# A change to a kernel

A Trainium2 kernel in raw Bass. Each change is traced through the code before it is run; then its result is given, and at the end why.

## The inputs

From the reference program:

~~~python
D_MODEL = 1024
BATCH = 1
SEQ = 256
DEPTH = 2
N_HEADS = 8
QK_NOPE_DIM = 64
QK_ROPE_DIM = 32
V_HEAD_DIM = 64
Q_LORA_RANK = 384
KV_LORA_RANK = 256
ROPE_THETA = 10000.0
Q_BLOCK = 128
CONV_CHANNELS = 512
CONV_WIDTH = 31
POOL_WINDOWS = (2, 4, 8, 16)
POOL_GROUPS = 4
POOL_CHANNELS = 512
POOL_GROUP_DIM = POOL_CHANNELS // POOL_GROUPS
N_BRANCHES = 3
D_FF = -(-8 * D_MODEL // (3 * 256)) * 256
EPS = 1e-6
IN_WIDTHS = (Q_LORA_RANK, KV_LORA_RANK, QK_ROPE_DIM, 2 * CONV_CHANNELS, POOL_CHANNELS, N_BRANCHES * D_MODEL)
D_IN = sum(IN_WIDTHS)
kernel_name = "hybrid_mla_conformer_pool_gated_block"
_drawn_inputs = setup_inputs
def setup_inputs(seed: int = 0) -> dict:
    key = jax.random.key(seed)
    ks = jax.random.split(key, 32)
    L, D = DEPTH, D_MODEL
    def dense(k, shape, fan_in):
        return jax.random.normal(k, shape, jnp.float32) * fan_in ** -0.5
    def gain(k, shape):
        return 1.0 + 0.02 * jax.random.normal(k, shape, jnp.float32)
    x = jax.random.normal(ks[0], (BATCH, SEQ, D), jnp.float32)
    offsets = jax.random.randint(ks[1], (BATCH, 1), 0, 4096, dtype=jnp.int32)
    positions = offsets + jnp.arange(SEQ, dtype=jnp.int32)[None, :]
    return {
        "x": x,
        "positions": positions,
        "mix_norm_pre": gain(ks[2], (L, D)),
        "w_in": dense(ks[3], (L, D, D_IN), D),
        "q_norm": gain(ks[4], (L, Q_LORA_RANK)),
        "w_uq": dense(ks[5], (L, Q_LORA_RANK, N_HEADS * (QK_NOPE_DIM + QK_ROPE_DIM)), Q_LORA_RANK),
        "kv_norm": gain(ks[6], (L, KV_LORA_RANK)),
        "w_uk": dense(ks[7], (L, KV_LORA_RANK, N_HEADS * QK_NOPE_DIM), KV_LORA_RANK),
        "w_uv": dense(ks[8], (L, KV_LORA_RANK, N_HEADS * V_HEAD_DIM), KV_LORA_RANK),
        "w_attn_o": dense(ks[9], (L, N_HEADS * V_HEAD_DIM, D), N_HEADS * V_HEAD_DIM),
        "conv_w": dense(ks[10], (L, CONV_WIDTH, CONV_CHANNELS), CONV_WIDTH),
        "conv_b": 0.02 * jax.random.normal(ks[11], (L, CONV_CHANNELS), jnp.float32),
        "conv_ln_g": gain(ks[12], (L, CONV_CHANNELS)),
        "conv_ln_b": 0.02 * jax.random.normal(ks[13], (L, CONV_CHANNELS), jnp.float32),
        "w_conv_o": dense(ks[14], (L, CONV_CHANNELS, D), CONV_CHANNELS),
        "pool_w": dense(ks[15], (L, POOL_GROUPS, POOL_GROUP_DIM, POOL_GROUP_DIM), POOL_GROUP_DIM),
        "pool_scale": 1.0 + 0.1 * jax.random.normal(ks[16], (L, POOL_CHANNELS), jnp.float32),
        "w_pool_o": dense(ks[17], (L, POOL_CHANNELS, D), POOL_CHANNELS),
        "w_mix_o": dense(ks[18], (L, D, D), D),
        "mix_norm_post": gain(ks[19], (L, D)),
        "ffn_norm_pre": gain(ks[20], (L, D)),
        "w_gate": dense(ks[21], (L, D, D_FF), D),
        "w_up": dense(ks[22], (L, D, D_FF), D),
        "w_down": dense(ks[23], (L, D_FF, D), D_FF),
        "ffn_norm_post": gain(ks[24], (L, D)),
    }
def setup_inputs(seed=0):
    import zlib
    import numpy as np
    out = dict(_drawn_inputs(seed))
    spreads = {}
    factors = {'q_norm': 8.0,
     'kv_norm': 8.0,
     'conv_ln_g': 12.088,
     'conv_ln_b': 21.094,
     'ffn_norm_post': 3.576,
     'pool_scale': 3.719}
    for name, (base, spread) in spreads.items():
        noise = np.random.default_rng([zlib.crc32(name.encode()), seed]).standard_normal(out[name].shape)
        drawn = base * np.exp(spread * noise) if base else spread * noise
        out[name] = __import__('jax').numpy.asarray(drawn.astype(out[name].dtype))
    for name, factor in factors.items():
        out[name] = (out[name] * factor).astype(out[name].dtype)
    return out
~~~

## The kernel

This version passes the check below. Parts that the changes do not touch are left out, as marked.

~~~python
from contextlib import ExitStack
import concourse.bass as bass
import numpy as np
from concourse import mybir
F32 = mybir.dt.float32
F32R = mybir.dt.float32r
I32 = mybir.dt.int32
ALU = mybir.AluOpType
ACT = mybir.ActivationFunctionType
AX_X = mybir.AxisListType.X
P = 128
LAYERS, SEQ, D = 2, 256, 1024
TOK = SEQ // P
KD = D // P
HEADS, NOPE, ROPE, VDIM = 8, 64, 32, 64
QK = NOPE + ROPE
HR = ROPE // 2
Q_RANK, KV_RANK = 384, 256
CONV, TAPS = 512, 31
# ... lines 20 to 22 left out
FT = D_FF // P
# ... lines 24 to 29 left out
WU = 1024
RING = 4
(U_G, U_A, U_CQ, U_CKV, U_Q, U_POOL, U_K, U_V, U_MT, U_GATE, U_POOLO, U_ATTNO, U_CONVO, U_MIX, U_FFN,
 U_LAST, U_DOWN, UNITS) = (0, 4, 8, 12, 16, 19, 23, 24, 25, 26, 50, 54, 58, 62, 70, 110, 114, 136)
# ... lines 34 to 55 left out
    before = PAIR[pair][:PAIR[pair].index(use)]
# ... lines 57 to 59 left out
    return len([u for u in upto if pair == 0 or u not in WIDE])
TP = (["X0", "X1", "X2", "X3", "HC0", "HC1", "CQ0", "CQ1", "CKV0", "CKV1", "Q0", "Q1", "Q2", "Q3", "MT0", "MT1",
       "K0", "K1", "K2", "K3", "P0", "P1", "P2", "P3", "O0", "P4", "P5", "P6", "P7", "O1",
# ... lines 63 to 69 stand in the diff
TP_FULL = (tp_fulls(T_USES - 2), tp_fulls(T_USES - 1))
M_Q, M_D, M_S, M_STAT = 0, 1, 2, 6
M_USES = 7
R_X, R_CQ, R_CKV, R_MIX, R_F, R_DOWN, NSTAT = 0, 2, 4, 6, 8, 10, 12
STAT_WIDTH = [D, D, Q_RANK, Q_RANK, KV_RANK, KV_RANK, D, D, D, D, D, D]
# ... lines 75 to 82 stand in the diff
def after_gate(i):
    half = i // 2
    if i % 2 == 0:
        return (half - 1 if 0 <= half - 1 < STEPS else None, half - 2 if 0 <= half - 2 < STEPS else None, None)
    return None, None, half - 2 if 0 <= half - 2 < STEPS else None
# ... lines 88 to 97 left out
def build(nc, W, par_d, const_d, gain_d, x_d, pos_d, out_d):
    with ExitStack() as ctx:
        def sb(name, shape, dt=F32):
            return ctx.enter_context(nc.sbuf_tensor(name, shape, dt))
        def sem(name):
            return ctx.enter_context(nc.semaphore(name))
        raw = sb("raw", [P, RING, WU])
        w_hi = sb("w_hi", [P, RING, WU], F32R)
        w_lo = sb("w_lo", [P, RING, WU], F32R)
# ... lines 107 to 109 left out
        hT_hi = sb("hT_hi", [P, FT, SEQ], F32R)
        hT_lo = sb("hT_lo", [P, FT, SEQ], F32R)
# ... lines 112 to 115 left out
        hc = sb("hc", [P, TOK, CONV])
        sg = sb("sg", [P, TOK, 512])
        u_sb = sb("u_sb", [P, TOK, 512])
# ... lines 119 to 122 left out
        gates = sb("gates", [P, TOK, 3 * D])
# ... lines 124 to 126 left out
        ident_r = sb("ident_r", [P, P], F32R)
        mask_r = sb("mask_r", [P, SEQ], F32R)
# ... lines 129 to 138 left out
        half = sb("half", [P, 1])
# ... lines 140 to 143 left out
        q_sb, k_sb = qk[:, 0], qk[:, 1]
        qk_flat = qk[:, :, :, :].rearrange("p a t n -> p (a t n)")
        probs = qk_flat[:, 0:1024].rearrange("p (b i n) -> p b i n", b=2, i=2)
# ... lines 147 to 152 stand in the diff
        hid = u_sb
        ident = const[:, K_ID:K_ID + P]
        ones = const[:, K_ONE:K_ONE + P]
        mask = const[:, K_MASK:K_MASK + P]
        acc = ctx.enter_context(nc.psum_tensor("acc", [P, 4, 512], F32))
        tp = ctx.enter_context(nc.psum_tensor("tp", [P, 2, 512], F32))
        misc = ctx.enter_context(nc.psum_tensor("misc", [P, 2, 512], F32))
        raw_in = [sem(f"raw_in{s}") for s in range(RING)]
        hi_done = sem("hi_done")
        lo_done = sem("lo_done")
        pool_lo = sem("pool_lo")
        unit_used = sem("unit_used")
        full = [sem(f"full{b}") for b in range(2)]
        free = [sem(f"free{b}") for b in range(4)]
        tp_full = [sem(f"tp_full{b}") for b in range(2)]
        tp_free = [sem(f"tp_free{b}") for b in range(2)]
        tp_hi = sem("tp_hi")
# ... lines 170 to 176 stand in the diff
        setup = sem("setup")
        ang_ready = sem("ang_ready")
        tables = sem("tables")
        half_set = sem("half_set")
        rhalf_done = sem("rhalf_done")
        mask_in = sem("mask_in")
# ... lines 183 to 214 left out
        def tokens(t):
            return slice(t * P, (t + 1) * P)
        def split3(ap, a):
            return ap.rearrange("p (a b) -> p a b", a=a)
        def f(ap):
            return ap.bitcast(F32)
        def lo_ready(eng, g):
            eng.wait_ge(pool_lo if on_pool(g) else lo_done, lo_count(g))
        def acc_full(eng, l, b, use):
# ... lines 224 to 228 left out
            else:
                eng.wait_ge(unit_used, l * UNITS + LAST_UNIT[pair][use] + 1)
        def acc_freed(eng, l, b, use):
            eng.wait_ge(free[b], l * FREED + freed(b // 2, use) + 1)
        def tp_filled(eng, l, n):
            if TP[n] == "MT1":
                eng.wait_ge(unit_used, l * UNITS + U_MT + 1)
            else:
                eng.wait_ge(tp_full[n % 2], l * TP_FULL[n % 2] + tp_fulls(n))
        def tp_emptied(eng, l, n):
            eng.wait_ge(tp_free[n % 2], l * (T_USES // 2) + n // 2 + 1)
        def hi_stored(eng, l, n):
            eng.wait_ge(tp_hi, l * len(HI_OF) + HI_OF.index(TP[n]) + 1)
        def misc_emptied(eng, l, b, use):
            eng.wait_ge(misc_free[b], l * M_USES + use + 1)
# ... lines 244 to 248 left out
        def _(sp):
            sp.dma_start(x[:, 0, :], x_d[0:P, :]).then_inc(x_in[0], 16)
            sp.dma_start(const[:, 0:K_ONE], const_d[:, 0:K_ONE]).then_inc(const_in, 16)
            sp.dma_start(par[:, :, :], par_d).then_inc(const_in, 16)
            sp.dma_start(pos_i[:, :], pos_d).then_inc(const_in, 16)
# ... lines 254 to 260 stand in the diff
                if l or n:
                    sp.wait_ge(yg_done, l * 8 + n * 4)
                sp.dma_start(gain[:, :], gain_d[l * 2 + n:l * 2 + n + 1, :].to_broadcast((P, D))
                             ).then_inc(gain_in, 16)
            for l in range(LAYERS):
                for u in range(UNITS):
                    load(l, u, unit_width(u))
# ... lines 268 to 271 left out
            for t in range(TOK):
                for h in range(2):
                    sp.wait_ge(x_ready[t], 4 * (LAYERS - 1) + 3 + h)
                    k = slice(512 * h, 512 * (h + 1))
                    sp.dma_start(out_d[t * P:(t + 1) * P, k], x[:, t, k]).then_inc(stored, 16)
            sp.wait_ge(stored, 16 * 2 * TOK)
        @block.tensor
        def _(pe):
            def mm3(out, a_hi, a_lo, b_hi, b_lo, start, stop):
                pe.matmul(out, a_hi, b_hi, start=start, stop=False)
                pe.matmul(out, a_hi, b_lo, start=False, stop=False)
                return pe.matmul(out, a_lo, b_hi, start=False, stop=stop)
            XT, HT = (xT_hi, xT_lo), (hT_hi, hT_lo)
            def tok_mm(g, t, kts, width, banks, srcT, first, last):
                s_hi, s_lo = srcT
                s = g % RING
                for i, kt in enumerate(kts):
                    for j, b in enumerate(banks):
                        c = (i * len(banks) + j) * width
                        mm = mm3(b, s_hi[:, kt, tokens(t)], s_lo[:, kt, tokens(t)],
# ... lines 292 to 294 left out
            for l in range(LAYERS):
# ... lines 296 to 306 left out
                def tp_wait(n):
                    if l * (T_USES // 2) + n // 2:
                        pe.wait_ge(tp_free[n % 2], l * (T_USES // 2) + n // 2)
                def misc_wait(b, use):
                    if l * M_USES + use:
                        pe.wait_ge(misc_free[b], l * M_USES + use)
                def col_group(u0, n, per, width, pair, use, srcT, kt0=0, beside=None, after=None, mid=None):
                    for i in range(n):
                        if beside:
                            beside(i)
                        unit_ready(u0 + i)
                        for t in range(TOK):
                            b = 2 * pair + t
                            if i == 0:
                                bank_free(b, use)
                            if t == 1 and i == n - 1 and mid:
                                mid()
                            kts = [kt0 + i * per + k for k in range(per)]
                            mm = tok_mm(base + u0 + i, t, kts, width, [acc[:, b, 0:width]], srcT,
                                        kt0, kt0 + n * per - 1)
                            if t == 1:
                                mm.then_inc(unit_used, 1)
                            elif i == n - 1:
                                mm.then_inc(full[pair], 1)
                        if after:
                            after(i)
                def transposes(n, blocks):
                    b = n % 2
                    tp_wait(n)
                    for i, (src, rows) in enumerate(blocks):
                        mm = pe.transpose(tp[0:rows, b, i * P:(i + 1) * P], src, ident)
                    mm.then_inc(tp_full[b], 1)
                def x_transposes(l, name, t):
                    for h in range(2):
# ... lines 341 to 346 left out
                        if n // 2:
                            pe.wait_ge(tp_free[b], n // 2)
                        for k in range(4):
                            mm = pe.transpose(tp[:, b, k * P:(k + 1) * P],
                                              x[:, t, (4 * h + k) * P:(4 * h + k + 1) * P], ident)
                        mm.then_inc(tp_full[b], 1)
                def first_group(u0, name, use):
                    for t in range(TOK):
# ... lines 355 to 357 left out
                        for i in range(4):
# ... lines 359 to 362 left out
                            mm = tok_mm(base + u0 + i, t, [2 * i, 2 * i + 1], 512, [acc[:, t, :]], XT, 0, KD - 1)
                            if t == 1:
                                mm.then_inc(unit_used, 1)
                            elif i == 3:
                                mm.then_inc(full[0], 1)
                def wide_group(u0, n, use, srcT, waits, ahead=None):
                    def one(i, t):
# ... lines 370 to 372 left out
                        mm = tok_mm(base + u0 + i, t, [i], 512, [acc[:, 2 * t, :], acc[:, 2 * t + 1, :]],
                                    srcT, 0, n - 1)
                        if t == 1:
                            mm.then_inc(unit_used, 1)
                        elif i == n - 1:
                            mm.then_inc(full[0], 1)
# ... lines 379 to 387 left out
                if l == 0:
                    x_transposes(0, "X", 0)
# ... lines 390 to 396 stand in the diff
                col_group(U_CQ, 4, 2, Q_RANK, 0, "CQ", XT, beside=hc_transposes)
                def cq_transposes(i):
                    if i == 2:
                        for t in range(TOK):
                            acc_freed(pe, l, t, "CQ")
                            transposes(TPN["CQ0"] + t, [(cq[:, t, c * P:(c + 1) * P], P) for c in range(3)])
                col_group(U_CKV, 4, 2, CKV_W, 1, "CKV", XT, beside=cq_transposes)
                for i in range(3):
                    unit_ready(U_Q + i)
                    for t in range(TOK):
# ... lines 407 to 410 left out
                        mm = tok_mm(base + U_Q + i, t, [i], 384, [acc[:, t, 0:384], misc[:, t, 0:384]], HT, 0, 2)
                        if t == 1:
                            mm.then_inc(unit_used, 1)
                        elif i == 2:
                            mm.then_inc(full[0], 1)
# ... lines 416 to 431 left out
                if l == 0:
                    pe.wait_ge(late_in, 16)
                for h in range(2):
                    misc_wait(h, M_D)
                    for g in range(2 * h, 2 * h + 2):
# ... lines 437 to 440 left out
                        mm = pe.matmul(misc[:, h, c + P:c + SEQ], u_sb[:, 1, g * P:(g + 1) * P],
                                       band[:, SEQ:BANDW], start=False, stop=True)
                    mm.then_inc(misc_full[h], 1)
                q_transposes(1)
                col_group(U_V, 1, 2, 512, 1, "V", HT, kt0=H_CKV)
                unit_ready(U_MT)
                for h in range(2):
                    misc_emptied(pe, l, h, M_D)
                    n = TPN["MT0"] + h
# ... lines 450 to 458 stand in the diff
                    if hh == 0:
                        pe.wait_ge(k_roped, l + 1)
                        pe.wait_ge(k_nope, l * TOK + (t + 1))
                    transposes(TPN["K0"] + n, [(k_sb[:, t, h * QK:(h + 1) * QK], QK)
                                               for h in range(4 * hh, 4 * hh + 4)])
                def scores(n):
                    hp, t = n // 2, n % 2
                    keys = (t + 1) * P
                    if n == 0 or n == 4:
                        for k in range(2):
                            tp_emptied(pe, l, TPN["K0"] + n // 2 + k)
                    if l == 0 and n == 0:
                        pe.wait_ge(mask_in, 1)
                    misc_wait(n % 2, M_S + n // 2)
                    pe.matmul(split3(misc[:, n % 2, 0:2 * keys], 2), ident_r[:, :],
                              mask_r[:, SEQ - keys:SEQ].unsqueeze(1).to_broadcast((P, 2, keys)),
# ... lines 475 to 484 stand in the diff
                    pe.wait_ge(exp_done, l * STEPS + (n + 1))
                    transposes(TPN[f"P{n}"], [(probs[:, n % 2, i, k * P:(k + 1) * P], P)
                                              for i in range(2) for k in range(t + 1)])
                def weighted_values(n):
                    hp, t = n // 2, n % 2
                    tp_emptied(pe, l, TPN[f"P{n}"])
                    for i in range(2):
                        h = 2 * hp + i
                        for k in range(t + 1):
                            mm = pe.matmul(misc[:, n % 2, i * VDIM:(i + 1) * VDIM],
                                           pT[:, n % 2, i * (t + 1) + k, :],
                                           v_sb[:, k, h * VDIM:(h + 1) * VDIM], start=k == 0, stop=k == t)
                    mm.then_inc(pv_done, 1)
# ... lines 498 to 523 left out
                def norm_variance():
                    pe.wait_ge(csum_done, l * 4 + 4)
                    misc_wait(1, M_STAT)
                    for t in range(TOK):
                        mm = pe.matmul(misc[:, 1, t:t + 1], csum[:, 1, tokens(t)], ones[:, 0:1],
                                       start=True, stop=True)
                    mm.then_inc(misc_full[1], 1)
                def norm_spread():
                    pe.wait_ge(diag_done, l * TOK + TOK)
                    pe.matmul(misc[:, 1, 0:SEQ], ones, diag[:, :], start=True, stop=True
                              ).then_inc(spread, 1)
                def pool_beside(i):
# ... lines 536 to 547 stand in the diff
                def merged_transposes(h):
                    for t in range(TOK):
                        pe.wait_ge(merged, l * 4 + (2 * h + t + 1))
# ... lines 551 to 558 stand in the diff
                col_group(U_CONVO + 2, 2, 2, 512, 1, "CONVO", HT, kt0=H_CONV, mid=lambda: merged_transposes(0))
                def mix_waits(i):
                    if i == 2:
                        merged_transposes(1)
                    if i % 4 == 0:
                        tp_emptied(pe, l, TPN["M0"] + i // 2)
                        tp_emptied(pe, l, TPN["M0"] + i // 2 + 1)
# ... lines 566 to 585 left out
                wide_group(U_DOWN, FT, "DOWN", HT, down_waits,
                           (lambda: x_transposes(l + 1, "X", 0)) if l + 1 < LAYERS else None)
        @block.scalar
        def _(act):
            act.dma_start(x[:, 1, :], x_d[P:2 * P, :]).then_inc(x_in[1], 16)
            act.preload_act_table(ACT.Sigmoid)
            for l in range(LAYERS):
# ... lines 593 to 599 stand in the diff
                    for first, end, col in unit_scales(u) or [(0, width, None)]:
                        by = 1.0 if col is None else par[:, l, col:col + 1]
                        ins = act.activation(w_hi[:, s, first:end], raw[:, s, first:end], ACT.Copy, scale=by)
                    ins.then_inc(hi_done, 1)
                def his(first, last):
                    for u in range(first, last):
                        hi(u)
# ... lines 607 to 622 left out
                def hi_T(name, dst, by=1.0):
                    n = TPN[name]
                    tp_filled(act, l, n)
                    w = dst.shape[1] * dst.shape[2]
                    act.activation(dst, split3(tp[0:dst.shape[0], n % 2, 0:w], dst.shape[1]), ACT.Copy, scale=by
                                   ).then_inc(tp_hi, 1)
# ... lines 629 to 659 left out
                his(4, 6)
                bank(0, "G")
                act.activation(sg[:, 0, :], acc[:, 0, :], ACT.Sigmoid, scale=stat(R_X)).then_inc(free[0], 1)
# ... lines 663 to 670 stand in the diff
                    n = TPN["HC0"] + t
# ... lines 672 to 678 stand in the diff
                                   scale=rstd(l, R_X + t)).then_inc(free[t], 1)
                his(16, 17)
                for t in range(TOK):
                    acc_freed(act, l, t, "CQ")
                    square(R_CQ + t, cq[:, t, 0:Q_RANK])
                for t in range(TOK):
                    hi_T(f"CQ{t}", hT_hi[:, H_CQ:H_CQ + 3, tokens(t)])
                his(17, 20)
                for t in range(TOK):
                    bank(2 + t, "CKV")
                    act.activation(cq[:, t, Q_RANK:Q_RANK + CKV_W], acc[:, 2 + t, 0:CKV_W], ACT.Copy,
                                   scale=rstd(l, R_X + t)).then_inc(free[2 + t], 1)
# ... lines 691 to 694 left out
                for t in range(TOK):
                    hi_T(f"CKV{t}", hT_hi[:, H_CKV:H_CKV + 2, tokens(t)])
                if l == 0:
                    act.wait_ge(ang_ready, 1)
                    act.activation(sin2[:, :, 0:HR], ang[:, 4], ACT.Sin, scale=-1.0)
                    act.activation(sin2[:, :, HR:ROPE], ang[:, 4], ACT.Sin)
# ... lines 701 to 710 stand in the diff
                    for t in range(TOK):
                        bank(t, "Q")
                        src, done = ((acc, free), (misc, misc_free))[half_]
                        act.activation(q_sb[:, t, 384 * half_:384 * (half_ + 1)], src[:, t, 0:384], ACT.Copy,
                                       scale=stat(R_CQ + t)).then_inc(done[t], 1)
                his(23, 27)
                for t in range(TOK):
# ... lines 718 to 727 stand in the diff
                    act.activation(k_sb[:, t, :].rearrange("p (h d) -> p h d", h=HEADS)[:, :, 0:NOPE],
                                   acc[:, t, :].rearrange("p (h d) -> p h d", h=HEADS), ACT.Copy,
                                   scale=stat(R_CKV + t)).then_inc(k_nope, 1)
                    act.wait_ge(k_nope, l * TOK + (t + 1))
# ... lines 732 to 740 stand in the diff
                    act.activation(v_sb[:, t, :], acc[:, 2 + t, :], ACT.Copy,
                                   scale=rstd(l, R_CKV + t)).then_inc(free[2 + t], 1)
# ... lines 743 to 748 stand in the diff
                def conv_silu():
                    act.wait_ge(scaled_done, l + 1)
                    for c in range(CT):
                        act.activation(sq[:, c, :], xc[:, c, :], ACT.Silu, scale=par[:, l, C_LG + c:C_LG + c + 1],
                                       bias=par[:, l, C_LB + c:C_LB + c + 1]).then_inc(csilu, 1)
                    act.wait_ge(csilu, l * CT + CT)
                    act.activation(hT_hi[:, H_CONV:H_CONV + CT, :], sq[:, :, :], ACT.Copy).then_inc(conv_hi, 1)
                def store_p(m):
# ... lines 757 to 761 left out
                    act.activation(pT[:, m % 2, 0:blocks, :], split3(tp[:, n % 2, 0:blocks * P], blocks),
                                   ACT.Copy).then_inc(tp_free[n % 2], 1)
                def exponentials(n):
                    keys = (n % 2 + 1) * P
# ... lines 766 to 771 left out
                for i in range(GATES):
# ... lines 773 to 776 left out
                    if i % 4 == 3:
                        pair, branch, h = j % 2, j // 2, j % 2
                        for t in range(TOK):
                            bank(2 * pair + t, f"GATE{j}")
                            act.activation(gates[:, t, branch * D + 512 * h:branch * D + 512 * (h + 1)],
                                           acc[:, 2 * pair + t, :], ACT.Tanh,
                                           scale=rhalf[:, l * TOK + t:l * TOK + t + 1]
# ... lines 784 to 791 stand in the diff
                    s_n, p_n, _ = after_gate(i)
                    if p_n is not None:
# ... lines 794 to 805 stand in the diff
                for t in range(TOK):
                    hi_T(f"M{2 + t}", xT_hi[:, 4:8, tokens(t)], 0.5)
                his(68, 70)
                entry(U_FFN, "F", R_F, "MIX", l, R_MIX, l * 4 + 2)
                his(74, 78)
# ... lines 811 to 841 left out
        def _(dve):
            dve.memset(hcT[:, :, 0:TAPS - 1], 0.0).then_inc(pad_zero, 1)
            dve.wait_ge(const_in, 48)
            def post_norm(l, t, which):
# ... lines 846 to 854 left out
                for h in range(2):
                    k = slice(512 * h, 512 * (h + 1))
# ... lines 857 to 859 left out
            for l in range(LAYERS):
                base = l * UNITS
                def lo(u):
# ... lines 863 to 869 stand in the diff
                            out=w_lo[:, s, first:end], in0=raw[:, s, first:end], scalar=par[:, l, col:col + 1],
                            in1=f(w_hi[:, s, first:end]), op0=ALU.mult, op1=ALU.subtract)
                    if not unit_scales(u):
                        ins = dve.tensor_tensor(w_lo[:, s, 0:width], raw[:, s, 0:width], f(w_hi[:, s, 0:width]),
                                                ALU.subtract)
                    ins.then_inc(lo_done, 1)
                def los(first, last):
                    for u in range(first, last):
                        lo(u)
# ... lines 879 to 884 left out
                def lo_T(name, dst, src_hi):
                    n = TPN[name]
                    hi_stored(dve, l, n)
                    a = dst.shape[1]
                    dve.tensor_tensor(dst, split3(tp[0:dst.shape[0], n % 2, 0:a * dst.shape[2]], a), f(src_hi),
                                      ALU.subtract).then_inc(tp_free[n % 2], 1)
# ... lines 891 to 916 left out
                tapped = [0]
                def taps(count):
                    for c, k in TAP_ORDER[tapped[0]:tapped[0] + count]:
                        i = l * len(TAP_ORDER) + tapped[0]
                        src = hcT[:, c, k:k + SEQ]
                        w = par[:, l, C_CW + c * TAPS + k:C_CW + c * TAPS + k + 1]
                        if k == 0:
                            ins = dve.tensor_scalar(cacc[:, c, :], src, w, par[:, l, C_CB + c:C_CB + c + 1],
                                                    ALU.mult, ALU.add)
                        else:
                            dve.wait_ge(conv_dve, i - CT + 1)
                            ins = dve.scalar_tensor_tensor(out=cacc[:, c, :], in0=src, scalar=w, in1=cacc[:, c, :],
                                                           op0=ALU.mult, op1=ALU.add)
                        ins.then_inc(conv_dve, 1)
                        tapped[0] += 1
# ... lines 932 to 938 left out
                los(3, 11)
                for t in range(TOK):
                    bank(2 + t, "A")
                    acc_freed(dve, l, t, "G")
# ... lines 943 to 965 stand in the diff
                    acc_freed(dve, l, t, "Q")
                    misc_emptied(dve, l, t, M_Q)
                qr = q_sb[:, :, :].rearrange("p t (h d) -> p t h d", h=HEADS)[:, :, :, NOPE:QK]
                rope(qr, qr).then_inc(q_roped, 1)
                los(23, 24)
                taps(3)
                los(24, 25)
# ... lines 973 to 975 left out
                dve.wait_ge(q_roped, l + 1)
                rope(k_sb[:, :, :].rearrange("p t (h d) -> p t h d", h=HEADS)[:, :, :, NOPE:QK],
# ... lines 978 to 998 stand in the diff
                def conv_centre():
                    dve.wait_ge(misc_full[0], l * 2 + 2)
                    dve.tensor_tensor(xc, cacc[:, :, :], misc[:, 0:1, 0:SEQ].to_broadcast((P, CT, SEQ)),
                                      ALU.subtract).then_inc(misc_free[0], 1)
                    misc_emptied(dve, l, 0, M_STAT)
                    dve.sem_inc(centred, 1)
                def conv_var():
                    dve.wait_ge(misc_full[1], l * 2 + 2)
                    dve.tensor_scalar(cvar[:, :], misc[:, 1, 0:TOK], EPS, None, ALU.add).then_inc(var_in, 1)
# ... lines 1008 to 1011 left out
                def conv_scale():
                    dve.wait_ge(spread, l + 1)
                    dve.tensor_tensor(xc, xc, misc[:, 1:2, 0:SEQ].to_broadcast((P, CT, SEQ)),
                                      ALU.mult).then_inc(misc_free[1], 1)
                    misc_emptied(dve, l, 1, M_STAT)
                    dve.sem_inc(scaled_done, 1)
                def conv_parts():
                    dve.wait_ge(conv_hi, l + 1)
                    dve.tensor_tensor(hT_lo[:, H_CONV:H_CONV + CT, :], sq[:, :, :],
                                      f(hT_hi[:, H_CONV:H_CONV + CT, :]), ALU.subtract).then_inc(conv_lo, 1)
                def maxima(n):
                    keys = (n % 2 + 1) * P
# ... lines 1024 to 1026 left out
                def divide(m):
# ... lines 1028 to 1031 left out
                    dve.tensor_tensor(split3(o_sb[:, t, 2 * hp * VDIM:2 * (hp + 1) * VDIM], 2),
                                      split3(misc[:, m % 2, 0:2 * VDIM], 2),
                                      rinv[:, m % 2, :].unsqueeze(2).to_broadcast((P, 2, VDIM)),
# ... lines 1035 to 1044 stand in the diff
                        divide(v_n)
                    lo(U_GATE + 4 + i)
                    if i in O_AFTER:
# ... lines 1048 to 1056 stand in the diff
                    g = gates[:, t, branch * D + 512 * h:branch * D + 512 * (h + 1)]
                    return dve.scalar_tensor_tensor(out=g, in0=g, scalar=1.0, in1=acc[:, b, :],
                                                    op0=ALU.add, op1=ALU.mult)
# ... lines 1060 to 1062 left out
                def merge(h):
                    gate_both(1, h, "CONVO")
                    for t in range(TOK):
                        acc_freed(dve, l, 2 * h + t, "CONVO")
                        dve.wait_ge(summed, l * 4 + (2 * h + t + 1))
                        g = gates[:, t, D + 512 * h:D + 512 * (h + 1)]
# ... lines 1069 to 1091 stand in the diff
                    name = f"M{n}"
                    hi_stored(dve, l, TPN[name])
                    dve.scalar_tensor_tensor(out=xT_lo[:, k, tokens(t)], in0=split3(tp[:, TPN[name] % 2, :], 4),
                                             scalar=0.5, in1=f(xT_hi[:, k, tokens(t)]), op0=ALU.mult,
                                             op1=ALU.subtract).then_inc(tp_free[TPN[name] % 2], 1)
# ... lines 1097 to 1140 left out
        def _(pool):
            pool.memset(half[:, :], -0.5).then_inc(half_set, 1)
# ... lines 1143 to 1149 left out
            def angles():
# ... lines 1151 to 1166 left out
                pool.sem_inc(ang_ready, 1)
            for l in range(LAYERS):
# ... lines 1169 to 1178 left out
                def lo(u):
                    g = base + u
                    assert on_pool(g)
                    s = g % RING
                    pool.wait_ge(hi_done, g + 1)
                    pool.tensor_tensor(w_lo[:, s, :], raw[:, s, :], f(w_hi[:, s, :]), ALU.subtract
                                       ).then_inc(pool_lo, 1)
                if l == 0:
                    lo(1)
                    lo(3)
                    pool.dma_start(const[:, K_ONE:NCONST], const_d[:, K_ONE:NCONST]).then_inc(late_in, 16)
# ... lines 1190 to 1216 left out
                pool.wait_ge(conv_dve, (l + 1) * len(TAP_ORDER))
# ... lines 1218 to 1231 left out
                lo(U_FFN)
                lo(U_FFN + 1)
                norm(R_MIX + 1)
                lo(U_FFN + 3)
                norm(R_F)
# ... lines 1237 to 1242 stand in the diff
    if U_CKV <= u < U_Q:
        return 2 * CKV_W
    if U_Q <= u < U_POOL:
        return HEADS * QK
    return 512 if u == U_MT else WU
def weight_stream(a):
    out = np.zeros((LAYERS, UNITS, P, WU), np.float32)
    def put(u0, w, per):
        L, K, n = w.shape
# ... lines 1252 to 1319 left out
~~~

## The check

Each version is built for the chip and then run in the instruction-level simulator with its race detector on. The run must end, and the outputs must be finite and agree with the reference within bounds. A version can fail by a data race, a semaphore race, a deadlock, NaN or inf, wrong values, a read of memory that it has not written, or a refusal by the build. The simulator fills memory that was never written with NaN and refuses most reads of bytes that still belong to an earlier tile.

## Change 1, to the kernel above

~~~diff
--- before.py
+++ after.py
@@ -63,7 +63,7 @@
        "M0", "M1", "M2", "M3", "F0", "F1", "F2", "F3"] + [f"H{i}" for i in range(10)] + ["HL0", "HL1"])
 TPN = {name: n for n, name in enumerate(TP)}
 T_USES = len(TP)
-HI_OF = [n for n in TP if n[:2] != "HC" and n[0] != "P"]
+HI_OF = [n for n in TP if n[:2] != "HC" and n[0] not in "PQK"]
 MUL_OF = [n for n in TP if n[0] in "XF"]
 def tp_fulls(n):
     return len([i for i in range(n % 2, n + 1, 2) if TP[i] != "MT1"])
@@ -75,8 +75,7 @@
 C_PRE, C_PREF, C_QN, C_KVN, C_PS, C_CB, C_LG, C_LB, C_CW, NPAR = 0, 8, 16, 19, 21, 25, 29, 33, 37, 161
 K_ID, K_FREQ, K_ONE, K_MASK, K_BAND, NCONST = 0, 128, 144, 272, 400, 1936
 BANDW = SEQ + P
-H_CQ, H_CKV, H_D, H_POOL, H_Q = 0, 3, 5, 9, 13
-H_K, H_O, H_CONV = 0, 13, 17
+H_CQ, H_CKV, H_O, H_POOL, H_CONV = 0, 3, 5, 9, 13
 STEPS = HEADS // 2 * TOK
 TAP_ORDER = [(c, k) for k in range(TAPS) for c in range(CT)]
 GATES = 24
@@ -147,6 +146,10 @@
         pT = qk_flat[:, 1024:2048].rearrange("p (b i n) -> p b i n", b=2, i=4)
         o_sb = qk_flat[:, 2048:3072].rearrange("p (t n) -> p t n", t=TOK)
         junk = qk_flat[:, 0:D]
+        pooled = sg[:, :, :].rearrange("p t n -> p (t n)").rearrange("p (g n) -> p g n", g=4)
+        q_t = [gates[:, hh, 2 * D:3 * D].rearrange("p (h s) -> p h s", h=4) for hh in range(2)]
+        k_t = [buf[:, :, :].rearrange("p t n -> p (t n)").rearrange("p (h s) -> p h s", h=4)
+               for buf in (u_sb, hc)]
         rope_a, rope_b = hc[:, 0, :], hc[:, 1, :]
         xc = hc[:, :, :].rearrange("p t n -> p (t n)").rearrange("p (c n) -> p c n", c=CT)
         sq = sg[:, :, :].rearrange("p t n -> p (t n)").rearrange("p (c n) -> p c n", c=CT)
@@ -170,7 +173,6 @@
         mul_done = sem("mul_done")
         misc_full = [sem(f"misc_full{b}") for b in range(2)]
         misc_free = [sem(f"misc_free{b}") for b in range(2)]
-        d_hi = sem("d_hi")
         const_in = sem("const_in")
         late_in = sem("late_in")
         x_in = [sem(f"x_in{t}") for t in range(TOK)]
@@ -254,7 +256,10 @@
             def load(l, u, width):
                 g = l * UNITS + u
                 if g >= RING:
-                    lo_ready(sp, g - RING)
+                    if (g - RING) % UNITS == U_MT:
+                        sp.wait_ge(unit_used, g - RING + 1)
+                    else:
+                        lo_ready(sp, g - RING)
                 sp.dma_start(raw[:, g % RING, 0:width], W[g * P:(g + 1) * P, 0:width]
                              ).then_inc(raw_in[g % RING], 16)
             def load_gain(l, n):
@@ -390,7 +395,7 @@
                 first_group(U_G, "X", "G")
                 col_group(U_A, 4, 2, 512, 1, "A", XT)
                 def hc_transposes(i):
-                    if i == 2:
+                    if i == 1:
                         for t in range(TOK):
                             acc_freed(pe, l, 2 + t, "A")
                             transposes(TPN["HC0"] + t, [(hc[:, t, c * P:(c + 1) * P], P) for c in range(CT)])
@@ -450,9 +455,8 @@
                     tp_wait(n)
                     for g in range(2 * h, 2 * h + 2):
                         s = (base + U_MT) % RING
-                        mm = mm3(tp[:, n % 2, (g % 2) * SEQ:(g % 2 + 1) * SEQ],
-                                 w_hi[:, s, g * P:(g + 1) * P], w_lo[:, s, g * P:(g + 1) * P],
-                                 hT_hi[:, H_D + g, :], hT_lo[:, H_D + g, :], True, True)
+                        mm = pe.matmul(tp[:, n % 2, (g % 2) * SEQ:(g % 2 + 1) * SEQ], raw[:, s, g * P:(g + 1) * P],
+                                       pooled[:, g, :], start=True, stop=True)
                     mm.then_inc(tp_full[n % 2] if h == 0 else unit_used, 1)
                 def k_transposes(n):
                     hh, t = n // 2, n % 2
@@ -475,10 +479,8 @@
                               start=True, stop=False)
                     for i in range(2):
                         h = 2 * hp + i
-                        q = slice(t * P, (t + 1) * P)
-                        mm = mm3(misc[:, n % 2, i * keys:(i + 1) * keys],
-                            hT_hi[0:QK, H_Q + h, q], hT_lo[0:QK, H_Q + h, q],
-                            hT_hi[0:QK, H_K + h, 0:keys], hT_lo[0:QK, H_K + h, 0:keys], False, i == 1)
+                        mm = pe.matmul(misc[:, n % 2, i * keys:(i + 1) * keys], q_t[h // 4][0:QK, h % 4, tokens(t)],
+                                       k_t[h // 4][0:QK, h % 4, 0:keys], start=False, stop=i == 1)
                     mm.then_inc(s_done, 1)
                 def p_transposes(n):
                     t = n % 2
@@ -536,12 +538,9 @@
                     if i == 0:
                         for h in range(2):
                             tp_emptied(pe, l, TPN["MT0"] + h)
-                    if i == 1:
                         norm_mean()
-                def attn_beside(i):
+                def norm_beside(i):
                     if i == 0:
-                        for half in range(2):
-                            tp_emptied(pe, l, TPN[f"O{half}"])
                         norm_variance()
                     if i == 1:
                         norm_spread()
@@ -551,8 +550,10 @@
                         transposes(TPN["M0"] + 2 * h + t, [(gates[:, t, (4 * h + k) * P:(4 * h + k + 1) * P], P)
                                                            for k in range(4)])
                 col_group(U_POOLO, 2, 2, 512, 0, "POOLO", HT, kt0=H_POOL, beside=pool_beside)
-                col_group(U_POOLO + 2, 2, 2, 512, 1, "POOLO", HT, kt0=H_POOL)
-                col_group(U_ATTNO, 2, 2, 512, 0, "ATTNO", HT, kt0=H_O, beside=attn_beside)
+                col_group(U_POOLO + 2, 2, 2, 512, 1, "POOLO", HT, kt0=H_POOL, beside=norm_beside)
+                for half in range(2):
+                    tp_emptied(pe, l, TPN[f"O{half}"])
+                col_group(U_ATTNO, 2, 2, 512, 0, "ATTNO", HT, kt0=H_O)
                 col_group(U_ATTNO + 2, 2, 2, 512, 1, "ATTNO", HT, kt0=H_O)
                 pe.wait_ge(conv_lo, l + 1)
                 col_group(U_CONVO, 2, 2, 512, 0, "CONVO", HT, kt0=H_CONV)
@@ -593,7 +594,7 @@
                 base = l * UNITS
                 def hi(u):
                     g = base + u
-                    s, width = g % RING, unit_width(u)
+                    s, width = g % RING, split_width(u)
                     act.wait_ge(raw_in[s], 16 * (g // RING + 1))
                     if g >= RING:
                         act.wait_ge(unit_used, g - RING + 1)
@@ -663,8 +664,8 @@
                 his(6, 8)
                 bank(1, "G")
                 act.activation(sg[:, 1, :], acc[:, 1, :], ACT.Sigmoid, scale=stat(R_X + 1)).then_inc(free[1], 1)
-                act.preload_act_table(ACT.Tanh)
-                his(8, 13)
+                act.preload_act_table(ACT.Tanh if l else ACT.Sin)
+                his(8, 12)
                 if l == 0:
                     act.wait_ge(pad_zero, 1)
                 for t in range(TOK):
@@ -672,7 +673,7 @@
                     tp_filled(act, l, n)
                     act.activation(hcT[:, :, TAPS - 1 + t * P:TAPS - 1 + (t + 1) * P],
                                    split3(tp[:, n % 2, :], CT), ACT.Copy).then_inc(tp_free[n % 2], 1)
-                his(13, 16)
+                his(12, 16)
                 for t in range(TOK):
                     bank(t, "CQ")
                     act.activation(cq[:, t, 0:Q_RANK], acc[:, t, 0:Q_RANK], ACT.Copy,
@@ -701,10 +702,6 @@
                     act.activation(cos2[:, :, 0:HR], ang[:, 5], ACT.Sin)
                     act.activation(cos2[:, :, HR:ROPE], ang[:, 5], ACT.Sin).then_inc(tables, 1)
                     act.preload_act_table(ACT.Tanh)
-                    act.activation(ident_r[:, :], ident, ACT.Copy)
-                    act.wait_ge(late_in, 16)
-                    act.activation(mask_r[:, 0:P], ident, ACT.Copy, scale=0.0)
-                    act.activation(mask_r[:, P:SEQ], mask, ACT.Copy).then_inc(mask_in, 1)
                 his(22, 23)
                 act.wait_ge(ssq_done, l * NSTAT + R_MIX)
                 for half_ in range(2):
@@ -718,10 +715,14 @@
                     bank(2 + t, "POOL")
                     act.activation(u_sb[:, t, :], acc[:, 2 + t, :], ACT.Copy,
                                    scale=rstd(l, R_X + t)).then_inc(free[2 + t], 1)
-                def hi_q(hh):
-                    for t in range(TOK):
-                        hi_T(f"Q{2 * hh + t}", hT_hi[0:QK, H_Q + 4 * hh:H_Q + 4 * hh + 4, tokens(t)])
-                hi_q(0)
+                def store_T(name, dst):
+                    n = TPN[name]
+                    tp_filled(act, l, n)
+                    act.activation(dst, split3(tp[0:QK, n % 2, :], 4), ACT.Copy).then_inc(tp_free[n % 2], 1)
+                def store_q(hh):
+                    for t in range(TOK):
+                        store_T(f"Q{2 * hh + t}", q_t[hh][0:QK, :, tokens(t)])
+                store_q(0)
                 his(27, 28)
                 for t in range(TOK):
                     bank(t, "K")
@@ -732,9 +733,9 @@
                     act.sem_inc(free[t], 1)
                 for h in range(2):
                     act.wait_ge(misc_full[h], l * 2 + 1)
-                    act.activation(hT_hi[:, H_D + 2 * h:H_D + 2 * h + 2, :], split3(misc[:, h, :], 2),
-                                   ACT.Copy).then_inc(d_hi, 1)
-                hi_q(1)
+                    act.activation(pooled[:, 2 * h:2 * h + 2, :], split3(misc[:, h, :], 2),
+                                   ACT.Copy).then_inc(misc_free[h], 1)
+                store_q(1)
                 his(28, 29)
                 for t in range(TOK):
                     bank(2 + t, "V")
@@ -743,6 +744,11 @@
                 his(29, 30)
                 for h in range(2):
                     hi_T(f"MT{h}", hT_hi[:, H_POOL + 2 * h:H_POOL + 2 * h + 2, :])
+                if l == 0:
+                    act.activation(ident_r[:, :], ident, ACT.Copy)
+                    act.wait_ge(late_in, 16)
+                    act.activation(mask_r[:, 0:P], ident, ACT.Copy, scale=0.0)
+                    act.activation(mask_r[:, P:SEQ], mask, ACT.Copy).then_inc(mask_in, 1)
                 def conv_square():
                     act.wait_ge(centred, l + 1)
                     act.activation(sq[:, :, :], xc, ACT.Square).then_inc(sq_done, 1)
@@ -784,8 +790,7 @@
                                            ).then_inc(free[2 * pair + t], 1)
                     if i < 2:
                         for n in range(2 * i, 2 * i + 2):
-                            k = slice(H_K + 4 * i, H_K + 4 * i + 4)
-                            hi_T(f"K{n}", hT_hi[0:QK, k, tokens(n % 2)])
+                            store_T(f"K{n}", k_t[i][0:QK, :, tokens(n % 2)])
                     if i in O_AFTER:
                         half_ = O_AFTER.index(i)
                         hi_T(f"O{half_}", hT_hi[:, H_O + 2 * half_:H_O + 2 * half_ + 2, :])
@@ -794,12 +799,12 @@
                         store_p(p_n)
                     if s_n is not None:
                         exponentials(s_n)
-                act.preload_act_table(ACT.Silu)
-                his(54, 55)
+                    if i == 18:
+                        act.preload_act_table(ACT.Silu)
                 conv_square()
-                his(55, 59)
+                his(54, 57)
                 conv_silu()
-                his(59, 65)
+                his(57, 65)
                 for t in range(TOK):
                     hi_T(f"M{t}", xT_hi[:, 0:4, tokens(t)], 0.5)
                 his(65, 68)
@@ -863,7 +868,7 @@
                     g = base + u
                     if on_pool(g):
                         return
-                    s, width = g % RING, unit_width(u)
+                    s, width = g % RING, split_width(u)
                     dve.wait_ge(hi_done, g + 1)
                     for first, end, col in unit_scales(u) or []:
                         ins = dve.scalar_tensor_tensor(
@@ -943,23 +948,28 @@
                     stat_ready(dve, l, R_X + t)
                     dve.scalar_tensor_tensor(out=hc[:, t, :], in0=acc[:, 2 + t, :], scalar=rstd(l, R_X + t),
                                              in1=sg[:, t, :], op0=ALU.mult, op1=ALU.mult).then_inc(free[2 + t], 1)
-                los(11, 14)
+                los(11, 12)
                 for t in range(TOK):
                     tp_emptied(dve, l, TPN["HC0"] + t)
+                taps(4)
+                los(12, 13)
                 taps(3)
-                los(14, 16)
-                taps(3)
+                for u in range(13, 16):
+                    lo(u)
+                    taps(2)
                 los(16, 17)
                 for t in range(TOK):
                     lo_T(f"CQ{t}", hT_lo[:, H_CQ:H_CQ + 3, tokens(t)], hT_hi[:, H_CQ:H_CQ + 3, tokens(t)])
                 los(17, 18)
+                taps(1)
                 for u in range(18, 22):
                     lo(u)
                     taps(2)
                 for t in range(TOK):
                     lo_T(f"CKV{t}", hT_lo[:, H_CKV:H_CKV + 2, tokens(t)], hT_hi[:, H_CKV:H_CKV + 2, tokens(t)])
+                taps(3)
                 los(22, 23)
-                taps(3)
+                taps(2)
                 if l == 0:
                     dve.wait_ge(tables, 1)
                 for t in range(TOK):
@@ -978,21 +988,9 @@
                      cq[:, :, k0:k0 + ROPE].unsqueeze(2)).then_inc(k_roped, 1)
                 los(25, 26)
                 taps(3)
-                los(26, 27)
-                def lo_q(hh):
-                    for t in range(TOK):
-                        k = slice(H_Q + 4 * hh, H_Q + 4 * hh + 4)
-                        lo_T(f"Q{2 * hh + t}", hT_lo[0:QK, k, tokens(t)], hT_hi[0:QK, k, tokens(t)])
-                lo_q(0)
-                los(27, 28)
-                taps(2)
-                for h in range(2):
-                    dve.wait_ge(d_hi, l * 2 + (h + 1))
-                    k = slice(H_D + 2 * h, H_D + 2 * h + 2)
-                    dve.tensor_tensor(hT_lo[:, k, :], split3(misc[:, h, :], 2), f(hT_hi[:, k, :]),
-                                      ALU.subtract).then_inc(misc_free[h], 1)
-                lo_q(1)
-                los(28, 30)
+                for u in range(26, 30):
+                    lo(u)
+                    taps(3)
                 for h in range(2):
                     k = slice(H_POOL + 2 * h, H_POOL + 2 * h + 2)
                     lo_T(f"MT{h}", hT_lo[:, k, :], hT_hi[:, k, :])
@@ -1035,10 +1033,6 @@
                                       ALU.mult).then_inc(misc_free[m % 2], 1)
                 for i in range(GATES):
                     s_n, _, v_n = after_gate(i)
-                    if i < 2:
-                        for n in range(2 * i, 2 * i + 2):
-                            k = slice(H_K + 4 * i, H_K + 4 * i + 4)
-                            lo_T(f"K{n}", hT_lo[0:QK, k, tokens(n % 2)], hT_hi[0:QK, k, tokens(n % 2)])
                     if s_n is not None:
                         maxima(s_n)
                     if v_n is not None:
@@ -1048,9 +1042,8 @@
                         half_ = O_AFTER.index(i)
                         k = slice(H_O + 2 * half_, H_O + 2 * half_ + 2)
                         lo_T(f"O{half_}", hT_lo[:, k, :], hT_hi[:, k, :])
-                    if i >= 2:
-                        taps(4)
-                taps(len(TAP_ORDER) - tapped[0])
+                    taps(4)
+                assert tapped[0] == len(TAP_ORDER), tapped
                 def gate(branch, h, t, use):
                     b = 2 * h + t
                     bank(b, use)
@@ -1069,23 +1062,21 @@
                         dve.tensor_tensor(gates[:, t, 512 * h:512 * (h + 1)], g,
                                           gates[:, t, 2 * D + 512 * h:2 * D + 512 * (h + 1)],
                                           ALU.add).then_inc(merged, 1)
-                los(54, 55)
                 conv_centre()
-                los(55, 56)
+                los(54, 56)
                 gate_both(2, 0, "POOLO")
-                los(56, 58)
                 conv_var()
+                los(56, 57)
+                conv_scale()
                 gate_both(2, 1, "POOLO")
-                los(58, 59)
-                conv_scale()
-                los(59, 60)
+                conv_parts()
+                los(57, 59)
                 gate_both(0, 0, "ATTNO")
-                los(60, 62)
-                conv_parts()
+                los(59, 61)
                 gate_both(0, 1, "ATTNO")
-                los(62, 64)
+                los(61, 63)
                 merge(0)
-                los(64, 65)
+                los(63, 65)
                 def lo_m(n):
                     h, t = n // 2, n % 2
                     k = slice(4 * h, 4 * h + 4)
@@ -1237,6 +1228,8 @@
                 norm(R_F + 1)
             norm(R_DOWN, LAYERS - 1)
             norm(R_DOWN + 1, LAYERS - 1)
+def split_width(u):
+    return 2 if u == U_MT else unit_width(u)
 def unit_width(u):
     if U_CQ <= u < U_CKV:
         return 2 * Q_RANK
~~~

### Trace

1. The hunks in order.
- `HI_OF` drops names starting with Q and K.
- The hT map becomes CQ 0-2, CKV 3-4, O 5-8, POOL 9-12, CONV 13-16.
- New aliases: `pooled` on `sg`; `q_t` on gates branch 2; `k_t` on `u_sb` and `hc`. `d_hi` goes.
- The load over U_MT's slot waits on `unit_used`.
- HC transposes move to i == 1.
- MT and the scores become single fp32 matmuls.
- `norm_mean`, `norm_variance` and `norm_spread` move earlier; the O waits move ahead of ATTNO.
- ACT: `split_width`, his ranges, later mask preparation, `store_T`, pooled stores that increment `misc_free`, Silu preload at i == 18.
- DVE: los and taps reshuffled, Q/K/D low parts removed, conv tail reordered.

2. tp counters. Q and K used `hi_T` (tp_hi +1) and `lo_T` (tp_free +1). `store_T` now gives only tp_free +1, and HI_OF drops exactly those names. CQ and CKV start with C and stay; HC and P were out already. Each use still frees its bank once. The increments pass between ACT and DVE, but PE's `tp_wait` separates successive uses of a bank. Counts agree.

3. MT reads `raw` directly. Who orders the DMA before PE? `unit_ready(U_MT)` has an unprinted body; printed `lo` waits hi_done, and `hi` waits `raw_in[s]`, so a lo wait in it carries the DMA. Slot 25 % 4 = 1 is reloaded by unit 29, which waits unit_used 26, incremented by MT's last matmul. Could that block? MT needs unit 25, misc_free from ACT's pooled stores, and tp banks from `store_q(1)`. ACT issues all of those before `his(29, 30)`, and `hi(29)` already waited for unit_used 26. Units 26-28 load ahead of 29. No cycle. In layer 1, g - 4 = 161, 161 % 136 = 25, unit_used 162: correct.

4. Does the two-column split lose a scale on MT? `hi_T` for MT uses by = 1.0. A pool scale varies along MT's output channels, which are the contraction rows of w_pool_o, so a per-partition column suits POOLO, not MT. `unit_scales` is left out; nothing printed shows a scale on unit 25.

5. `pooled` on `sg`: 2x512 = 4x256 columns. The old reader of sg is DVE's A product, which frees banks 2 and 3; PE waits for those before CKV, and ACT waits for CKV, so DVE is done. ACT writes pooled[2h:2h+2] after misc_full[h] and increments misc_free[h] to l*7+2; PE's `misc_emptied(pe, l, h, M_D)` waits for exactly that. The next writer is `conv_square` on ACT, after hi_T(MT1), whose `tp_filled` waits unit_used l*136+26. Both directions are ordered.

6. `q_t`: 1024 columns per hh, [96,4,128] per store, matching tp's [96,4,128]. Branch 2 gates are written at j = 4 and 5, i = 19 and 23. exponentials(7) comes at i = 16 (half 8, s_n = 7) and consumes a finished score, so PE has read q_t by then. `scores(0)` waits for K0 and K1, one per bank; the cumulative counts include Q0-Q3. Closed.

7. `k_t[0]` on `u_sb`: K0 and K1 are stored at i = 0. PE's reads of u_sb for D are before misc_full of both banks, which ACT has waited for. `k_t[1]` on `hc`: rope scratch ends with k_roped, waited for by PE ahead of the K transposes. The next writer is `conv_centre`, which waits misc_full[0] = 2l+2, issued by PE after the gate phase and every score. scores(4) waits for K2 and K3. Closed.

8. DVE lost its waits on K. `o_sb` overlaps k_sb (columns 2048 up). The divide is the first such write, for v_n = 0 at i = 5, and consumes PE's PV product. ACT passes K2/K3 `tp_filled` at i = 1, before the P stores that PV needs, so the transposes have finished reading.

9. hT map: CONV 13-16 is below FT = 22. It is written while POOL 9-12 and O 5-8 are still read, disjointly. O 5-8 is clear of CKV 3-4.

10. Operands. MT has fp32 on both sides; scores have fp32 q and k, 96 rows, at most 256 columns. The fp32r mask matmul opens the bank, and fp32 ones add with start=False. The Trainium skill states accumulation by has_written bits, and that the output is fp32, with no input-dtype clause. `mask_in` still precedes scores(0), and ACT reaches it before the gate loop.

11. HC moved: ACT `his(8, 12)` needs unit_used 8 at most. PE runs unit 8, then the transposes; ACT copies; hi(12) needs 9. hi(15) needs unit 11, whose lo DVE does in `los(11, 12)` before its HC wait. No cycle.

12. Taps: 4+3+6+1+8+3+2 = 27, +3 = 30, +3 = 33, +12 = 45, without hidden ones. The gate loop offers 96, total 141 against 124. Is that an overrun? The slice `TAP_ORDER[tapped:...]` caps it at 124, so the assert holds; the last real tap is near i = 19. The first four taps are k = 0 for each c, and later ones wait conv_dve.

13. Conv tail, for deadlock.
- `norm_mean` before unit 50 depends on pool after 124 taps; `divide(6)` at i = 17 frees its misc bank.
- `conv_centre`, then `conv_square`, then hi 54, 55 (units 50, 51 used).
- `norm_variance` before unit 52 needs the square. DVE gates POOLO pair 0 (done at 51), then conv_var.
- Unit 52 runs, so hi(56) (unit_used 53) and lo(56) proceed. `norm_spread` before unit 53 needs diag. conv_scale, then conv_silu, hi(57) (unit 53), conv_parts.
- hi(58) needs unit 54, whose banks gate_both(2,0) freed; hi(60) needs 56; hi(62) needs 58, after conv_lo and gate_both(0,0); hi(64) needs 60, before the mid transposes on unit 61. All are reachable.

14. One open dependency: pool's order around the csum and diag work is left out. A pool lo of unit 57 or later ahead of diag would close a cycle, since hi(57) now follows conv_silu. No printed line places one there.

15. Silu preload at i = 18 precedes Tanh at 19 and 23. The Trainium skill says a back-end pass places a load before every activation needing one, so only time is at stake.

16. Nothing printed yields a fault. The riskiest new access is `k_t[1]` sharing `hc` with rope scratch and xc, closed by `k_roped` before and `misc_full[0]` after. The remaining risk is the unseen pool order and `unit_ready`. The forecast is a pass.

Verdict before the run: it passes the check (chance of passing: 80 in 100).

### Result

The version passed the check. It also gave the right result on a Trainium2 chip.

## Why change 1 passed

A near version failed with a semaphore race:

~~~text
SemaphoreRace: Activation (I-5316) increments semaphore 104:hi_done from 25 to 26 and is not ordered after DVE (I-6704)'s wait for it >= 23, which can be met by Activation (I-5292) (incremented it to 23) and also by this update: on hardware the wait may pass after either.
~~~

From that version to this one:

~~~diff
--- before.py
+++ after.py
@@ -595,11 +595,8 @@
                 def hi(u):
                     g = base + u
-                    s, width = g % RING, unit_width(u)
+                    s, width = g % RING, split_width(u)
                     act.wait_ge(raw_in[s], 16 * (g // RING + 1))
                     if g >= RING:
                         act.wait_ge(unit_used, g - RING + 1)
-                    if u == U_MT:
-                        act.sem_inc(hi_done, 1)
-                        return
                     for first, end, col in unit_scales(u) or [(0, width, None)]:
                         by = 1.0 if col is None else par[:, l, col:col + 1]
@@ -872,9 +869,6 @@
                     if on_pool(g):
                         return
-                    s, width = g % RING, unit_width(u)
+                    s, width = g % RING, split_width(u)
                     dve.wait_ge(hi_done, g + 1)
-                    if u == U_MT:
-                        dve.sem_inc(lo_done, 1)
-                        return
                     for first, end, col in unit_scales(u) or []:
                         ins = dve.scalar_tensor_tensor(
@@ -1235,4 +1229,6 @@
             norm(R_DOWN, LAYERS - 1)
             norm(R_DOWN + 1, LAYERS - 1)
+def split_width(u):
+    return 2 if u == U_MT else unit_width(u)
 def unit_width(u):
     if U_CQ <= u < U_CKV:
~~~

The most fragile place is the hand-off of unit 25, `U_MT`. PE now reads it from `raw`, yet it still needs its place in the cumulative counts `hi_done` and `lo_done`.

The near version kept the place with `act.sem_inc(hi_done, 1)` and no activation. In layer 0 this is the message's 25 to 26. DVE's wait for 23 is `dve.wait_ge(hi_done, g + 1)` for unit 22, meant to be met by that unit's activation. The Trainium skill says that sequencer-only work waits only for dispatch of earlier engine instructions, not their completion. The bare increment can therefore arrive while the activations of units 22 to 24 are in flight, so the count no longer proves that `w_hi` of unit 22 is written.

Here `split_width` returns 2, so `hi(25)` is a real two-column `act.activation`, and `ins.then_inc(hi_done, 1)` fires on its completion, behind the earlier activations in ScalarE's strict FIFO. `lo(25)` likewise carries `lo_done` on a DVE instruction.

The rule comes from the skill page; the message confirms it for `hi_done`. The other bare increment printed on ScalarE, `act.sem_inc(free[t], 1)`, stands behind `act.wait_ge(k_nope, ...)`, which waits for completion. DVE's `dve.sem_inc(centred, 1)` and `dve.sem_inc(scaled_done, 1)` stand behind `misc_emptied` in the same way. The lines before `pool.sem_inc(ang_ready, 1)` are left out.

The trace in hindsight. The forecast was right. The reasons are incomplete, though: step 4 examined the two-column split only for a lost scale, and no step asked why unit 25 still issues an activation at all, which is what keeps `hi_done` in order. Step 16 ranked `k_t[1]` on `hc` as the riskiest access; its closing lines hold. Steps 3 and 14 rested on left-out lines (`unit_ready`, the pool's order), step 4 on the unprinted `unit_scales`, and step 12 on assuming no hidden taps. The passing check and the chip's right result settle that no deadlock arose from the pool's order, that the tap assert held, and that step 10's mixed fp32r and fp32 accumulation was accepted and gave right values.

To carry over. When a change drops an engine's work on one item but keeps its place in a cumulative semaphore, check that the increment still rides on an engine instruction, or follows a wait for the earlier ones' completion or an explicit drain, or is ordered after every wait that does not count it, because a bare sequencer increment can overtake work in flight.
